# A change to a kernel

A Trainium2 kernel in raw Bass for eight cores. Each change is traced through the code before it is run; then its result is given, and at the end why.

## The inputs

From the reference program:

~~~python
D_MODEL = 2048
BATCH = 4
SEQ = 2048
DEPTH = 1
DEC_BATCH = 128
DEC_SEQ = 8
PAST_LEN = 8192
N_META = 16
HEAD_DIM = 64
ATTN_WIDTH = D_MODEL // 2
CONV_CH = D_MODEL - ATTN_WIDTH
N_HEADS = ATTN_WIDTH // HEAD_DIM
N_KV_HEADS = 4
GQA_GROUP = N_HEADS // N_KV_HEADS
KV_WIDTH = N_KV_HEADS * HEAD_DIM
IN_COLS = ATTN_WIDTH + 2 * KV_WIDTH + 2 * CONV_CH
WINDOW = 128
BLOCK = 128
ROPE_THETA = 500000.0
ROT_DIM = HEAD_DIM // 4
CONV_K = 31
D_FF = 4 * D_MODEL
RMS_EPS = 1e-6
LN_EPS = 1e-5
MASK_VALUE = -1e30
def setup_inputs(seed: int = 0) -> dict:
    key = jax.random.key(seed)
    ks = jax.random.split(key, 20)
    f32 = jnp.float32
    nrm = lambda k, shape, scale: jax.random.normal(k, shape, f32) * scale
    return {
        'x_prompt': nrm(ks[0], (BATCH, SEQ, D_MODEL), 1.0),
        'x_sample': nrm(ks[1], (DEC_BATCH, DEC_SEQ, D_MODEL), 1.0),
        'cache_k': nrm(ks[2], (DEPTH, DEC_BATCH, WINDOW, N_KV_HEADS, HEAD_DIM), 1.0),
        'cache_v': nrm(ks[3], (DEPTH, DEC_BATCH, WINDOW, N_KV_HEADS, HEAD_DIM), 1.0),
        'state_conv': nrm(ks[4], (DEPTH, DEC_BATCH, CONV_K - 1, CONV_CH), 0.5),
        'meta_tokens': nrm(ks[5], (N_META, D_MODEL), 1.0),
        'norm_mix': 1.0 + nrm(ks[6], (DEPTH, D_MODEL), 0.02),
        'w_in': nrm(ks[7], (DEPTH, D_MODEL, IN_COLS), D_MODEL ** -0.5),
        'attn_sinks': nrm(ks[8], (DEPTH, N_HEADS), 0.5),
        'w_dw': nrm(ks[9], (DEPTH, CONV_K, CONV_CH), CONV_K ** -0.5),
        'b_dw': nrm(ks[10], (DEPTH, CONV_CH), 0.02),
        'conv_ln_g': 1.0 + nrm(ks[11], (DEPTH, CONV_CH), 0.02),
        'conv_ln_b': nrm(ks[12], (DEPTH, CONV_CH), 0.02),
        'w_out': nrm(ks[13], (DEPTH, ATTN_WIDTH + CONV_CH, D_MODEL), (ATTN_WIDTH + CONV_CH) ** -0.5),
        'norm_mlp': 1.0 + nrm(ks[14], (DEPTH, D_MODEL), 0.02),
        'w_up': nrm(ks[15], (DEPTH, D_MODEL, D_FF), D_MODEL ** -0.5),
        'w_down': nrm(ks[16], (DEPTH, D_FF, D_MODEL), D_FF ** -0.5),
        'norm_final': 1.0 + nrm(ks[17], (D_MODEL,), 0.02),
    }
~~~

## The kernel

This version passes the check below. Parts that the changes do not touch are left out, as marked.

~~~python
import numpy as np
from contextlib import ExitStack
import concourse.bass as bass
import concourse.mybir as mybir
from concourse.bass_utils import run_bass_kernel_spmd
F32 = mybir.dt.float32
BF16 = mybir.dt.bfloat16
AF = mybir.ActivationFunctionType
ALU = mybir.AluOpType
D = 2048
NCORES = 8
HW = 616
def _a32(x):
    return (x + 31) // 32 * 32
def build_nc():
    nc = bass.Bass("TRN2", target_bir_lowering=False)
    def din(name, shape):
        return nc.dram_tensor(name, shape, F32, kind="ExternalInput").ap()
    def dout(name, shape):
        return nc.dram_tensor(name, shape, F32, kind="ExternalOutput").ap()
    xin = din("xin", [1280, D])
    ckT = din("ckT", [128, 16 * 2 * 128])
# ... lines 23 to 46 left out
    with es:
# ... lines 48 to 50 left out
        def alloc(name, shape, dtype, at=None):
# ... lines 52 to 60 left out
            if at is None:
                cur[0] = off + _a32(nbytes)
            return t
        def sem(name):
            return es.enter_context(nc.semaphore(name))
        xT = alloc("xT", [128, 16, 1280], BF16)
        KT = alloc("KT", [128, 2, 1280], BF16)
# ... lines 68 to 76 left out
        QT = alloc("QT", [128, 2, 9, 512], BF16)
        ATc = alloc("ATc", [128, 8, 1152], BF16)
        AT = alloc("AT", [128, 16, 1152], BF16, at=offs["QT"])
        W = [alloc("W%d" % i, [128, 16, 512], BF16) for i in range(2)]
# ... lines 81 to 112 left out
        UT = [alloc("UT%d" % i, [128, 1056 + HW], BF16, at=offs["gbc"] + i * 3360) for i in range(2)]
        sig = [alloc("sig%d" % i, [128, 416], F32, at=offs["xnb0"] + i * 1664) for i in range(2)]
        diag = [alloc("diag%d" % i, [128, 32, 32], BF16, at=offs["xnb0"] + 3328 + i * 2048) for i in range(2)]
        MT = alloc("MT", [128, 4, 1664], BF16, at=offs["ATc"])
        yb = alloc("yb", [128, 8, 384], BF16, at=offs["xnb0"])
# ... lines 118 to 125 left out
        PB = [es.enter_context(nc.psum_tensor("pb%d" % i, [128, 512], F32)) for i in range(4)]
        sc45 = es.enter_context(nc.psum_tensor("sc45", [128, 1024], F32))
        PB += [sc45[:, 0:512], sc45[:, 512:1024]]
        PB += [es.enter_context(nc.psum_tensor("pb%d" % i, [128, 512], F32)) for i in (6, 7)]
        S4 = sc45[:].rearrange("p (i j) -> p i j", j=256)
        def pbf(i):
            return PB[i][:].bitcast(BF16)[:, 0:512].rearrange("p (j t) -> p j t", j=4)
        def pbh(i):
            return PB[i][:].bitcast(BF16)
        s_pool = sem("s_pool")
        s_ident = sem("s_ident")
# ... lines 137 to 166 left out
        s_qt = sem("s_qt")
        s_qe = sem("s_qe")
        d_kvo = sem("d_kvo")
        s_gb = sem("s_gb")
        s_ga = sem("s_ga")
        s_sig = sem("s_sig")
        s_u = sem("s_u")
        d_hist = [sem("d_hist%d" % i) for i in range(2)]
        d_m = sem("d_m")
        s_diag = sem("s_diag")
        s_cm = sem("s_cm")
        s_y = sem("s_y")
        d_kc = sem("d_kc")
        d_vc = sem("d_vc")
# ... lines 181 to 197 left out
        s_uot = sem("s_uot")
# ... lines 199 to 210 left out
        s_t2 = sem("s_t2")
        s_silu = sem("s_silu")
        d_h = [sem("d_h%d" % i) for i in range(5)]
        s_om = sem("s_om")
        s_oh = sem("s_oh")
        s_um = sem("s_um")
        s_ur = sem("s_ur")
        s_ua = sem("s_ua")
        s_dm = sem("s_dm")
        s_dh = sem("s_dh")
        d_y = sem("d_y")
        wtiles = [("qkv", i) for i in (2, 0, 1)] + [("ab", i) for i in range(4)] + [("oa", 0), ("oa", 1), ("oc", 0), ("oc", 1)]
        for s_ in range(4):
            wtiles += [("up", s_, i) for i in range(4)] + [("down", s_, i) for i in range(4)]
        wcount = []
        tot = [0, 0]
        for t, wt in enumerate(wtiles):
            tot[t % 2] += 0 if t == 0 else 32 if wt[0] == "ab" else 16
            wcount.append(tot[t % 2])
        T_AB, T_OUT, T_MLP = 3, 7, 11
        wlast = [(s_qm, 10), (s_qm, 19), (s_qm, 28)] + [(s_ga, 6 * (i + 1)) for i in range(4)] + \
            [(s_om, 18 * (i + 1)) for i in range(4)]
        for s_ in range(4):
            wlast += [(s_um, 12 * (4 * s_ + i + 1)) for i in range(4)]
            wlast += [(s_dm, 9 * (4 * s_ + i + 1)) for i in range(4)]
        TG = [(96, 480), (480, 864), (864, 1280)]
        qitems = [(ti, b) for ti in (2, 0, 1) for b in range(0 if ti == 2 else 1, 10)]
        nq = len(qitems)
        n_copies = 0
        qc_after = []
        for (ti, b) in qitems:
            n_copies += 1 if ti < 2 else (3 if b in (8, 9) else 2)
            qc_after.append(n_copies)
        n_sums = 0
        ra_after = []
        for (ti, b) in qitems:
            n_sums += 4 if (ti == 2 and b in (8, 9)) else 2
            ra_after.append(n_sums)
        units = [(9, kvh) for kvh in range(4)] + \
            [(qbk, jp, ip) for qbk in range(1, 9) for jp in range(2) for ip in range(2)]
        NU = len(units)
        CP = (1, 2, 0)
        MID = []
        step = [0, 0]
        def half():
            MID.append(("h1" if step[1] == 0 else "h2", step[0], 0))
            step[0], step[1] = (step[0], 1) if step[1] == 0 else (step[0] + 1, 0)
        for c in range(8):
            MID.append(("d", c, 0))
            for tg in range(3):
                MID.append(("g", c, tg))
                half()
                if tg == 1 and c > 0:
                    MID.append(("c", c - 1, 2))
                elif tg == 2 and c > 0:
                    MID.append(("c", c - 1, 0))
                    half()
                MID.append(("v", c, tg))
                half()
            if c > 0:
                MID.append(("c", c - 1, 1))
                half()
            if 0 < c < 7:
                half()
        MID += [("s", 0, 0), ("s", 1, 0)]
        half()
        for fill in ("aa", "a", "a", "2a", "0", "a", "1", "a", "a"):
            for f in fill:
                MID.append(("a", sum(m[0] == "a" for m in MID), 0) if f == "a" else ("c", 7, int(f)))
            half()
        while step[0] < NU + 3:
            half()
        def uporder(s_, ft):
            if s_ == 0 and ft == 0:
                return [(fc, tg) for tg in range(3) for fc in range(4)]
            return [(fc, tg) for fc in range(4) for tg in range(3)]
        def Hview(ut):
            return ut[:, 1056:1664].rearrange("p (s j) -> p s j", j=38)
        def hb(b):
            return h[:, :, b - 1, :]
        LB = [(0, 1), (4, 5), (0, 1)]
        OUT = [(0, b) for b in (1, 2, 3, 4, 5, 6, 7, 9, 8)] + [(dg, b) for dg in range(1, 4) for b in range(1, 10)]
        OUT += [(dg, b) for dg in range(2) for b in range(1, 10)] + [(dg, b) for b in range(1, 10) for dg in (2, 3)]
        OB = [i % 3 if i < 8 else (2, 3, 6, 7)[i % 4] if i < 36 else i % 4 for i in range(72)]
        OP = [max([j for j in range(i) if OB[j] == OB[i]] + [-1]) for i in range(72)]
        LN_PE = {9 + 2 * j: (j // 2, j % 2) for j in range(6)}
        LN_DVE = {13: [("v", 0, 0)], 16: [("v", 1, 0)], 20: [("v", 2, 0)]}
        for j in range(12):
            LN_DVE.setdefault(13 + 2 * j, []).append(("c" if j < 6 else "s", (j % 6) // 2, j % 2))
        def dve_groups(n):
            return (0, 2) if n < 10 else (0,)
        def act_groups(n):
            return (1, 3) if n < 10 else (1, 2, 3)
        def evd_after(n):
            return 2 * (n + 1) if n < 10 else 20 + n - 9
        def eva_after(n):
            return 2 * (n + 1) if n < 10 else 20 + 3 * (n - 9)
        def wwait(e, t):
            e.wait_ge(d_w[t % 2], wcount[t])
        def pe_norm_tr(e, n, xb):
            e.wait_ge(s_xn, n + 1)
            for g in range(4):
                if n >= 1 and g in dve_groups(n - 1):
                    e.wait_ge(s_evd, evd_after(n - 2) + dve_groups(n - 1).index(g) + 1)
                elif n >= 1:
                    e.wait_ge(s_eva, eva_after(n - 2) + act_groups(n - 1).index(g) + 1)
                for j in range(4):
                    c = g * 4 + j
                    ins = e.transpose(pbf(4 + g)[:, j, :], xb[:, c * 128:(c + 1) * 128], ident[:])
                ins.then_inc(s_tr, 1)
# ... lines 321 to 340 left out
                e.wait_ge(s_w0[q], 1)
                for qi in range(2):
                    if q == 0:
                        e.wait_ge(s_evd, 2 * (qi + 1))
                        e.wait_ge(s_eva, 2 * (qi + 1))
                    for kc in range(4 * q, 4 * q + 4):
                        ins = e.matmul(PB[qi][:], xT[:, kc, qi * 128:(qi + 1) * 128], W[0][:, kc, :],
                                       start=(kc == 0), stop=(kc == 15))
                    if q == 3:
                        ins.then_inc(s_qm, 1)
        def pe_qkv_tr(e, qi):
            ti, b = qitems[qi]
            k, k3 = qi % 2, qi % 3
            e.wait_ge(s_ra, ra_after[qi])
            if qi >= 2:
                e.wait_ge(s_qe, qi - 1)
            for i in range(4 if ti < 2 else 2):
                ins = e.transpose(pbf(2 + k)[:, i, :], qb[k3][:, i * 128:(i + 1) * 128], ident[:])
            ins.then_inc(s_qt, 1)
        def pe_gate(e, c, tg):
            t0, t1_ = TG[tg]
            i = 3 * c + tg
            Wt = W[(T_AB + c // 2) % 2]
            wwait(e, T_AB + c // 2)
            if i >= 2:
                e.wait_ge(s_u, i - 1)
            else:
                e.wait_ge(s_qc, qc_after[-1])
                e.wait_ge(s_rm, 2 * nq)
                e.wait_ge(s_qe, nq)
            o = 256 + (c % 2) * 128
            for kc in range(16):
                ins = e.matmul(PB[(2 * i) % 3][:, 0:t1_ - t0], Wt[:, kc, o:o + 128], xT[:, kc, t0:t1_],
                               start=(kc == 0), stop=(kc == 15))
            ins.then_inc(s_gb, 1)
        def pe_value(e, c, tg):
            t0, t1_ = TG[tg]
            i = 3 * c + tg
            Wt = W[(T_AB + c // 2) % 2]
            if i >= 1:
                e.wait_ge(s_sig, i)
            o = (c % 2) * 128
            for kc in range(16):
                ins = e.matmul(PB[(2 * i + 1) % 3][:, 0:t1_ - t0], Wt[:, kc, o:o + 128], xT[:, kc, t0:t1_],
                               start=(kc == 0), stop=(kc == 15))
            ins.then_inc(s_ga, 1)
        def pe_conv(e, c, g):
            bank, dg = PB[3], diag[c % 2]
            e.wait_ge(s_diag, c + 1)
            e.wait_ge(d_m, 256 * (c + 1))
            if 3 * c + CP[g] > 0:
                e.wait_ge(s_y, 3 * c + CP[g])
            else:
                e.wait_ge(s_qe, nq)
            if c == 7:
                e.wait_ge(s_uop, 2)
            for m in range(8):
                for q in range(4):
                    if g < 2:
                        o = g * 512 + 4 * m
                        out, rhs = bank[32 * q:32 * q + 32, 0:512], MT[:, q, o:o + 512]
                    else:
                        out = bank[32 * q:32 * q + 32, 0:128].rearrange("p (s t) -> p s t", t=8)
                        rhs = MT[:, q, 1054:1662].rearrange("p (s j) -> p s j", j=38)[:, :, 4 * m:4 * m + 8]
                    ins = e.matmul(out, dg[:, 4 * m + q, :], rhs, start=(m == 0), stop=(m == 7),
                                   tile_position=(0, 32 * q))
            ins.then_inc(s_cm, 1)
        def pe_scores(e, a):
            qbk = units[a][0]
            if a >= 1:
                e.wait_ge(s_ex, a)
            else:
                e.wait_ge(s_evd, 20)
                e.wait_ge(s_eva, 20)
                e.wait_ge(s_qe, nq)
                e.wait_ge(d_kc, 16)
            if qbk < 9:
                _, jp, ip = units[a]
                for i in range(2):
                    for x in range(2):
                        r = slice(64 * x, 64 * x + 64)
                        ins = e.matmul(S4[:, 2 * x + i, :], QT[r, jp, qbk - 1, (2 * ip + i) * 128:(2 * ip + i) * 128 + 128],
                                       KT[r, jp, (qbk - 1) * 128:(qbk + 1) * 128], start=True, stop=True)
            else:
                kvh = units[a][1]
                jp, h0 = kvh // 2, (kvh % 2) * 64
                for i in range(4):
                    q_i = QT[h0:h0 + 64, jp, 8, i * 128:(i + 1) * 128]
                    e.matmul(S4[:, i, 128:256], q_i, KT[h0:h0 + 64, jp, 1152:1280], start=True, stop=True)
                    for s4 in range(4):
                        ins = e.matmul(S4[32 * s4:32 * s4 + 32, i, 0:128], q_i[:, 32 * s4:32 * s4 + 32],
                                       KcT[h0:h0 + 64, 4 * i + s4, jp, :], start=True, stop=True,
                                       tile_position=(h0, 32 * s4))
            ins.then_inc(s_sc, 1)
        def pe_ptr(e, a):
            pb = Pb[a % 2]
            e.wait_ge(s_ex, a + 1)
            if a >= 1:
                e.wait_ge(s_pe, a)
            for j in range(8 if units[a][0] == 9 else 4):
                ins = e.transpose(pbh(6)[:, j * 128:(j + 1) * 128], pb[:, j % 4, (j // 4) * 128:(j // 4) * 128 + 128],
                                  ident[:])
            ins.then_inc(s_pt, 1)
# ... lines 444 to 463 left out
        def pe_otr(e, a):
            ob = Ob[a % 2][:].rearrange("p i d -> p (i d)")
            e.wait_ge(s_ob, a + 1)
            if a >= 1:
                e.wait_ge(s_at, a)
            for k in range(2):
                ins = e.transpose(pbh(7)[:, 528 + k * 128:656 + k * 128], ob[:, k * 128:(k + 1) * 128], ident[:])
            ins.then_inc(s_ot, 1)
        def pe_step(e, what, n):
            if what == "h1":
                if n < NU:
                    pe_scores(e, n)
            else:
                if 0 <= n - 1 < NU:
                    pe_ptr(e, n - 1)
                if 0 <= n - 3 < NU:
                    pe_otr(e, n - 3)
                if 0 <= n - 2 < NU:
                    pe_values(e, n - 2)
        def pe_states(e, prompt):
            e.wait_ge(s_u, 24)
            if prompt:
                e.wait_ge(s_y, 21)
            n, c0 = (32, 0) if prompt else (128, 32)
            for half_ in range(2):
                for j in range(4):
                    ins = e.transpose(PB[2 * prompt + half_][0:n, j * 128:(j + 1) * 128],
                                      uf[:, half_ * 4 + j, c0:c0 + n], identf[:])
                ins.then_inc(s_uot, 1)
        def pe_ln(e, tg, q):
            if tg == 0:
                e.wait_ge(s_oh, 8)
            elif tg == 1:
                e.wait_ge(s_ex, NU)
            elif q == 0:
                e.wait_ge(s_mean, 1)
            else:
# ... lines 501 to 505 left out
        def pe_out(e, i):
# ... lines 507 to 509 left out
            if i < 2:
                e.wait_ge(s_uos, i + 1)
            elif i == 2:
                e.wait_ge(s_uop, 1)
            if i < 8:
                e.wait_ge(s_at, 4 if b == 9 else 4 + 4 * b)
            elif i == 8:
                e.wait_ge(s_at, NU)
                e.wait_ge(s_pe, NU)
                e.wait_ge(s_y, 24)
            if OP[i] >= 0:
                e.wait_ge(s_oh, OP[i] + 1)
# ... lines 522 to 533 left out
        def pe_up(e, s_, ft, q):
# ... lines 535 to 537 left out
            wwait(e, tile)
            if s_ == 0 and ft == 0:
                e.wait_ge(s_evd, evd_after(9 + 3 * (tg + 1)))
                e.wait_ge(s_eva, eva_after(9 + 3 * (tg + 1)))
# ... lines 542 to 565 left out
        def pe_program(e):
# ... lines 567 to 570 left out
            e.wait_ge(s_ident, 1)
            for i in range(nq + 3):
                if i == 2:
                    pe_qkv_first(e)
                if i < 10:
                    pe_norm_tr(e, i, xnb_a[i % 3])
                if 2 <= i - 1 < nq:
                    pe_qkv_proj(e, i - 1)
                if 0 <= i - 3 < nq:
                    pe_qkv_tr(e, i - 3)
            for what, c, tg in MID:
                if what == "g":
                    pe_gate(e, c, tg)
                elif what == "v":
                    pe_value(e, c, tg)
                elif what == "c":
                    pe_conv(e, c, tg)
                elif what in ("h1", "h2"):
                    pe_step(e, what, c)
                elif what == "s":
                    pe_states(e, c)
                elif what == "a":
                    pe_out(e, c)
            for i in range(8, 72):
# ... lines 595 to 597 left out
                dg, b = OUT[i]
                if i >= 54 and dg == 3 and b >= 3:
                    pe_norm_tr(e, 10 + b - 3, xnb_b[(b - 2) % 3])
            for s_ in range(4):
                for ft in range(4):
                    for q in range(12):
                        pe_up(e, s_, ft, q)
                        if s_ == 0 and ft == 0 and q in (1, 2):
                            pe_norm_tr(e, 16 + q, xnb_b[(7 + q) % 3])
                for dg in range(4):
                    for b in range(1, 10):
                        pe_down(e, s_, dg, b)
        def act_x_block(e, b):
            sc = 2 * b
            e.wait_ge(d_xs[b % 4], 16 * (b // 4 + 1))
            if b >= 3:
                e.wait_ge(s_tr, 4 * (b - 2))
            e.activation(out=xnb_a[b % 3][:], in_=xs[b % 4][:], func=AF.Square, scale=float(1.0 / np.sqrt(D)),
                         accum_out=stat[:, sc:sc + 1]).then_inc(s_sq, 1)
            e.wait_ge(s_sq, b + 1)
            e.activation(out=stat[:, sc + 1:sc + 2], in_=stat[:, sc:sc + 1], func=AF.Sqrt,
                         bias=1e-6).then_inc(s_sqrt, 1)
        def act_sq_part(e, n, blk, dg, scr):
            if n >= 2:
                e.wait_ge(s_sqp, n - 1)
            e.activation(out=scr, in_=h[:, dg, blk - 1, :], func=AF.Square, scale=float(1.0 / np.sqrt(D)),
                         accum_out=sqp[:, 9 * (n // 36) + blk - 1, dg:dg + 1]).then_inc(s_sqp, 1)
        def act_sqrt(e, n, sc):
            e.wait_ge(s_ms, n - 9)
            e.activation(out=stat[:, sc + 1:sc + 2], in_=stat[:, sc:sc + 1], func=AF.Sqrt,
                         bias=1e-6).then_inc(s_sqrt, 1)
        def act_norm_ev(e, n, dst, blk):
            for g in act_groups(n):
                e.wait_ge(s_tr, 4 * n + g + 1)
                e.activation(out=dst[:, g * 4:(g + 1) * 4, blk * 128:(blk + 1) * 128], in_=pbf(4 + g),
                             func=AF.Copy).then_inc(s_eva, 1)
        def act_qkv_copy(e, qi):
            ti, b = qitems[qi]
            k, k3 = qi % 2, qi % 3
            bank = PB[k]
            e.wait_ge(s_qm, qi + 1)
            if qi >= 3:
                e.wait_ge(s_qt, qi - 2)
            if ti < 2:
                e.activation(out=qb[k3][:].rearrange("p (i u d) -> p u i d", u=2, d=64),
                             in_=bank[:].rearrange("p (u i d) -> p u i d", u=2, d=64),
                             func=AF.Copy).then_inc(s_qc, 1)
            else:
                e.activation(out=qb[k3][:, 0:256], in_=bank[:, 0:256], func=AF.Copy).then_inc(s_qc, 1)
                e.activation(out=Vg[:, b, :, 0:64], in_=bank[:, 256:512].rearrange("p (h d) -> p h d", d=64),
                             func=AF.Copy).then_inc(s_qc, 1)
                if b in (8, 9):
                    e.activation(out=kvf[k][:], in_=bank[:], func=AF.Copy).then_inc(s_qc, 1)
        def act_qkv_ev(e, qi):
            ti, b = qitems[qi]
            src = pbf(2 + qi % 2)
            e.wait_ge(s_qt, qi + 1)
            if ti < 2:
                e.wait_ge(s_xn, 10)
                e.wait_ge(s_sq, 10)
            if ti < 2 and b < 9:
                ins = e.activation(out=QT[:, ti, b - 1, :].rearrange("p (i t) -> p i t", i=4), in_=src, func=AF.Copy)
            elif ti < 2:
                ins = e.activation(out=QT[:, ti, 8, :].rearrange("p (s i t) -> p i s t", i=4, t=8),
                                   in_=src.rearrange("p i (s t) -> p i s t", t=8), func=AF.Copy)
            else:
                ins = e.activation(out=KT[:, :, b * 128:(b + 1) * 128], in_=src[:, 0:2, :], func=AF.Copy)
            ins.then_inc(s_qe, 1)
        def act_gate(e, c, tg):
            i = 3 * c + tg
            n = TG[tg][1] - TG[tg][0]
            e.wait_ge(s_gb, i + 1)
            if i >= 2:
                e.wait_ge(s_u, i - 1)
            else:
                e.wait_ge(s_tr, 40)
                e.wait_ge(s_xn, 10)
            e.activation(out=sig[i % 2][:, 0:n], in_=PB[(2 * i) % 3][:, 0:n], func=AF.Tanh,
                         scale=0.5).then_inc(s_sig, 1)
        def act_exp(e, a):
            k = a % 2
# ... lines 679 to 690 left out
        def act_ln(e, tg, q):
            src = yT[:, :, tg * 384:(tg + 1) * 384]
            if tg == 0:
                e.wait_ge(s_y, 24)
                if q == 1:
                    e.wait_ge(d_m, 2048)
            else:
                e.wait_ge(s_lm, 2 * tg + q - 1)
            if q == 0:
                e.activation(out=yb[:], in_=src, func=AF.Copy).then_inc(s_yb, 1)
            else:
                e.activation(out=ysq[:], in_=src, func=AF.Square).then_inc(s_yb, 1)
        def act_mean(e, tg):
            e.wait_ge(s_lm, 2 * tg + 1)
            e.activation(out=mean[tg][:], in_=PB[LB[tg][0]][:, 0:384], func=AF.Identity,
                         scale=1.0 / 1024).then_inc(s_mean, 1)
        def act_rstd(e, tg):
            e.wait_ge(s_var, tg + 1)
            e.activation(out=rstd[tg][:], in_=rstd[tg][:], func=AF.Ln, bias=1e-5).then_inc(s_ln, 1)
            e.wait_ge(s_ln, tg + 1)
            e.activation(out=rstd[tg][:], in_=rstd[tg][:], func=AF.Exp, scale=-0.5).then_inc(s_rstd, 1)
        def act_silu(e, tg, c):
            c0, c1 = tg * 384, (tg + 1) * 384
            e.wait_ge(s_t2, 2 * tg + c // 4 + 1)
            if tg == 0 and c == 0:
                e.wait_ge(s_cm, 24)
            e.activation(out=ATc[:, c, c0:c1], in_=yT[:, c, c0:c1], func=AF.Silu, scale=convp[:, c, 1:2],
                         bias=convp[:, c, 2:3]).then_inc(s_silu, 1)
        def act_program(e):
            for j in range(nq + 6):
                if 0 <= j - 4 < nq:
                    act_qkv_copy(e, j - 4)
                if j == 2:
# ... lines 724 to 726 left out
                    e.activation(out=W[0][:, 8:12, :], in_=wst[2][:], func=AF.Copy).then_inc(s_w0[2], 1)
                elif 4 <= j <= 11:
                    act_norm_ev(e, j - 2, xT, j - 2)
                if j < 10:
                    act_x_block(e, j)
                if 0 <= j - 6 < nq:
                    act_qkv_ev(e, j - 6)
            for what, c, tg in MID:
                if what == "g":
                    act_gate(e, c, tg)
                elif what == "h1" and c < NU:
                    act_exp(e, c)
                elif what == "s" and c == 0:
                    for half_ in range(2):
                        e.wait_ge(s_uot, half_ + 1)
# ... lines 742 to 757 left out
            for i in range(36, 72):
                dg, b = OUT[i]
                e.wait_ge(s_oh, i + 1)
                act_sq_part(e, i - 36, b, dg, sqscr[i % 2][:])
                if dg == 2 and b >= 4:
                    act_norm_ev(e, 10 + b - 4, xT2, b - 4)
                if dg == 3:
# ... lines 765 to 787 left out
        def g4():
            return gbc[:].rearrange("p (d n) -> p d n", d=4)
        def dve_norm(e, n, src, dst, sc, gain):
            rs = stat[:, sc + 1:sc + 2]
            e.wait_ge(s_sqrt, n + 1)
            e.reciprocal(rs, rs).then_inc(s_rc, 1)
            e.wait_ge(s_rc, n + 1)
            e.scalar_tensor_tensor(out=dst, in0=src, scalar=rs, in1=gain, op0=ALU.mult,
                                   op1=ALU.mult).then_inc(s_xn, 1)
        def dve_norm_end(e, blk):
            n = 18 + blk
            rs = stat[:, 41 + 2 * blk:42 + 2 * blk]
            e.wait_ge(s_sqrt, n + 1)
            e.reciprocal(rs, rs).then_inc(s_rc, 1)
            e.wait_ge(s_rc, n + 1)
            e.wait_ge(s_hg, 18 + blk)
            hq = h[:, 3, blk - 1, :]
            e.scalar_tensor_tensor(out=hq, in0=hq, scalar=rs, in1=gbc[:, 1536:2048], op0=ALU.mult,
                                   op1=ALU.mult).then_inc(s_xn, 1)
            hv = h[:, 0:3, blk - 1, :] if blk < 9 else h[:, 2, 8, :]
            e.tensor_scalar(hv, hv, rs, None, op0=ALU.mult).then_inc(s_xn, 1)
        def dve_ms(e, n, blk, sc):
            e.wait_ge(s_sqp, 18 + 2 * blk if n < 19 else 63 + blk)
            e.tensor_reduce(out=stat[:, sc:sc + 1], in_=sqp[:, n - 10, :], op=ALU.add,
                            axis=mybir.AxisListType.X).then_inc(s_ms, 1)
        def dve_norm_ev(e, n, dst, blk):
            for g in dve_groups(n):
                e.wait_ge(s_tr, 4 * n + g + 1)
                e.tensor_copy(dst[:, g * 4:(g + 1) * 4, blk * 128:(blk + 1) * 128], pbf(4 + g)).then_inc(s_evd, 1)
        def dve_rope(e, qi):
            ti, b = qitems[qi]
            k, k3 = qi % 2, qi % 3
            nh = 8 if ti < 2 else 4
            outp = ti == 2 and b in (8, 9)
            psrc = PB[k][:, 0:64 * nh].rearrange("p (h d) -> p h d", d=64)
            r = rt[k][:].rearrange("p a b -> p (a b)").rearrange("p (h a d) -> p h a d", a=2, d=16)[:, 0:nh]
# ... lines 824 to 836 left out
            else:
# ... lines 838 to 840 left out
                for dst in [qb[k3][:, 0:256]] + ([kvf[k][:, 0:256]] if outp else []):
                    dv = dst.rearrange("p (h d) -> p h d", d=64)
                    dsts.append([dv[:, :, 0:8], dv[:, :, 8:16]])
            for do in dsts:
                for j in range(2):
                    e.tensor_tensor(out=do[j], in0=ra[j], in1=rb[j], op=ALU.add).then_inc(s_ra, 1)
        def dve_consts(e):
            e.wait_ge(s_pool, 3)
            e.tensor_copy(ident[:], identf[:]).then_inc(s_ident, 1)
            e.tensor_reduce(out=pat[:], in_=identf[:].rearrange("p (a i) -> p i a", i=32), op=ALU.add,
                            axis=mybir.AxisListType.X).then_inc(s_pat, 1)
            e.wait_ge(s_pat, 1)
            e.tensor_scalar(pat[:], pat[:], 0.5, None, op0=ALU.mult).then_inc(s_pat, 1)
            for q in range(4):
                e.wait_ge(s_gm, q + 1)
                e.tensor_copy(gbc[:, q * 512:(q + 1) * 512], PB[q][:]).then_inc(s_gc, 1)
        def dve_diag(e, c):
            if c == 0:
                e.wait_ge(d_convp, 16)
                e.wait_ge(d_convw, 16)
                e.wait_ge(s_pat, 2)
                e.wait_ge(s_tr, 40)
            if c >= 2:
                e.wait_ge(s_cm, 3 * (c - 1))
            e.tensor_tensor(out=diag[c % 2][:], in0=pat[:].unsqueeze(1).to_broadcast([128, 32, 32]),
                            in1=convw[:, c, :].unsqueeze(2).to_broadcast([128, 32, 32]),
                            op=ALU.mult).then_inc(s_diag, 1)
        def dve_u(e, c, tg):
            t0, t1_ = TG[tg]
            n = t1_ - t0
            i = 3 * c + tg
            ut, sg, ba = UT[c % 2], sig[i % 2], PB[(2 * i + 1) % 3]
            if tg == 0 and c >= 2:
                e.wait_ge(d_m, 256 * (c - 1))
            if tg == 2:
                e.wait_ge(d_hist[c % 2], 16 * (c // 2 + 1))
                hv = Hview(ut)[:, :, 0:30]
                e.tensor_scalar(hv, hv, 2.0, None, op0=ALU.mult)
            e.wait_ge(s_ga, i + 1)
            e.wait_ge(s_sig, i + 1)
            if tg < 2:
                e.scalar_tensor_tensor(out=ut[:, t0 - 96:t1_ - 96], in0=sg[:, 0:n], scalar=1.0, in1=ba[:, 0:n],
                                       op0=ALU.add, op1=ALU.mult).then_inc(s_u, 1)
            else:
                e.scalar_tensor_tensor(out=ut[:, 768:1056], in0=sg[:, 0:288], scalar=1.0, in1=ba[:, 0:288],
                                       op0=ALU.add, op1=ALU.mult)
                e.scalar_tensor_tensor(out=Hview(ut)[:, :, 30:38],
                                       in0=sg[:, 288:416].rearrange("p (s t) -> p s t", t=8), scalar=1.0,
                                       in1=ba[:, 288:416].rearrange("p (s t) -> p s t", t=8),
                                       op0=ALU.add, op1=ALU.mult)
                e.scalar_tensor_tensor(out=uf[:, c, :], in0=sg[:, 256:416], scalar=1.0, in1=ba[:, 256:416],
                                       op0=ALU.add, op1=ALU.mult).then_inc(s_u, 1)
        def dve_y(e, c, g):
            bank, n = PB[3], 512 if g < 2 else 128
            e.wait_ge(s_cm, 3 * c + CP[g] + 1)
            if c == 0 and g == 2:
                e.wait_ge(d_kvo, 34 * 16)
                e.wait_ge(s_qt, nq)
            elif c == 4 and g == 2:
                e.wait_ge(s_sc, 4)
                e.wait_ge(s_pv, 4)
            e.tensor_scalar(yT[:, c, g * 512:g * 512 + n], bank[:, 0:n], convp[:, c, 0:1], None,
                            op0=ALU.add).then_inc(s_y, 1)
        def q22(t):
            return t[:].rearrange("p (x i) -> p x i", x=2)
        def dve_max(e, a):
            qbk = units[a][0]
            k = a % 2
            e.wait_ge(s_sc, a + 1)
            if a == 0:
                e.wait_ge(d_masks, 16)
                e.wait_ge(d_sink, 16)
                e.tensor_scalar(nsnk[:], snk[:], -1.0, None, op0=ALU.mult).then_inc(s_nsk, 1)
                e.wait_ge(s_nsk, 1)
            if qbk < 9:
                if qbk == 1:
                    e.tensor_tensor(out=S4[:, :, 0:128], in0=S4[:, :, 0:128],
                                    in1=masks[:, 0, :].unsqueeze(1).to_broadcast([128, 4, 128]),
                                    op=ALU.add).then_inc(s_mk, 1)
                    e.wait_ge(s_mk, a + 1)
                e.copy_predicated(S4[:, :, 0:128],
                                  masks[:, 1, :].bitcast(mybir.dt.uint16).unsqueeze(1).to_broadcast([128, 4, 128]),
                                  S4[:, :, 128:256]).then_inc(s_mg, 1)
                e.wait_ge(s_mg, a - 3)
                _, jp, ip = units[a]
                sin = S4[:, :, 0:128]
                sk4 = nsnk[:, 8 * jp:8 * jp + 8].rearrange("p (x i) -> p x i", x=2)[:, :, 2 * ip:2 * ip + 2]
            else:
                e.tensor_tensor(out=S4[:, :, :], in0=S4[:, :, :],
                                in1=masks[:, 4:12, :].rearrange("p (i u) j -> p i (u j)", u=2),
                                op=ALU.add).then_inc(s_mk, 1)
                e.wait_ge(s_mk, a + 1)
                kvh = units[a][1]
                sin = S4[:, :, :]
                sk4 = nsnk[:, 16 + kvh:17 + kvh].unsqueeze(2).to_broadcast([128, 2, 2])
            e.tensor_reduce(out=mx[k][:], in_=sin, op=ALU.max, axis=mybir.AxisListType.X).then_inc(s_rx, 1)
            e.wait_ge(s_rx, a + 1)
            if a >= 2:
                e.wait_ge(s_ex, a - 1)
            e.scalar_tensor_tensor(out=q22(negm[k]), in0=q22(mx[k]), scalar=-0.125, in1=sk4, op0=ALU.mult,
# ... lines 941 to 945 left out
        def dve_pt(e, a):
# ... lines 947 to 951 left out
            if units[a][0] == 9:
                e.tensor_copy(pt[:].rearrange("p u i t -> p (u i t)"), pbh(6)).then_inc(s_pe, 1)
                return
            e.tensor_tensor(out=pt[:, 1, :, :], in0=src, in1=masks[:, 2, :].unsqueeze(1).to_broadcast([128, 4, 128]),
                            op=ALU.mult)
# ... lines 957 to 971 left out
        def dve_oev(e, a):
# ... lines 973 to 977 left out
            if qbk < 9:
                _, jp, ip = units[a]
                e.tensor_copy(QT[:, jp, qbk - 1, :].rearrange("p (x i t) -> p x i t", x=2, i=2)[:, :, ip, :],
                              ot.rearrange("p (x t) -> p x t", x=2)).then_inc(s_at, 1)
                return
            kvh = units[a][1]
            jp, ho = kvh // 2, (kvh % 2) * 256
# ... lines 985 to 993 left out
        def dve_step(e, what, n):
            if what == "h1":
                if n < NU:
                    dve_max(e, n)
            else:
                if 0 <= n - 1 < NU:
                    dve_pt(e, n - 1)
                if 0 <= n - 2 < NU:
                    dve_onorm(e, n - 2)
                if 0 <= n - 3 < NU:
                    dve_oev(e, n - 3)
        def dve_var(e, tg):
            e.wait_ge(s_mean, tg + 1)
            e.tensor_tensor(out=rstd[tg][:], in0=mean[tg][:], in1=mean[tg][:], op=ALU.mult).then_inc(s_msq, 1)
            e.wait_ge(s_lm, 2 * tg + 2)
            e.wait_ge(s_msq, tg + 1)
            e.scalar_tensor_tensor(out=rstd[tg][:], in0=PB[LB[tg][1]][:, 0:384], scalar=1.0 / 1024, in1=rstd[tg][:],
                                   op0=ALU.mult, op1=ALU.subtract).then_inc(s_var, 1)
        def dve_center(e, tg, half_):
            yv = yT[:, 4 * half_:4 * half_ + 4, tg * 384:(tg + 1) * 384]
            e.wait_ge(s_mean, tg + 1)
            e.wait_ge(s_yb, 2 * tg + 2)
            e.tensor_tensor(out=yv, in0=yv, in1=mean[tg][:].unsqueeze(1).to_broadcast([128, 4, 384]),
                            op=ALU.subtract).then_inc(s_t1, 1)
        def dve_scale(e, tg, half_):
            yv = yT[:, 4 * half_:4 * half_ + 4, tg * 384:(tg + 1) * 384]
            e.wait_ge(s_t1, 2 * tg + half_ + 1)
            e.wait_ge(s_rstd, tg + 1)
            e.tensor_tensor(out=yv, in0=yv, in1=rstd[tg][:].unsqueeze(1).to_broadcast([128, 4, 384]),
                            op=ALU.mult).then_inc(s_t2, 1)
        def dve_out(e, i):
            dg, b = OUT[i]
            hv = h[:, dg, b - 1, :]
            if i == 0:
                e.wait_ge(d_h[0], 16)
            elif i == 4:
                e.wait_ge(d_h[4], 16)
            elif i < 36 and b == 1:
                e.wait_ge(d_h[dg], 16)
            elif i >= 36:
                e.wait_ge(s_oh, OUT.index((dg, b)) + 1)
            e.wait_ge(s_om, i + 1)
            e.tensor_tensor(out=hv, in0=hv, in1=PB[OB[i]][:], op=ALU.add).then_inc(s_oh, 1)
        def dve_w0(e, q):
            e.wait_ge(d_w0[q], 16)
            e.tensor_copy(W[0][:, 4 * q:4 * q + 4, :], wst[q][:]).then_inc(s_w0[q], 1)
        def dve_program(e):
            dve_consts(e)
            for j in range(nq + 4):
                if 0 <= j - 4 < nq:
                    dve_rope(e, j - 4)
                if j == 2:
# ... lines 1046 to 1048 left out
                    dve_w0(e, 3)
                elif 4 <= j <= 11:
                    dve_norm_ev(e, j - 2, xT, j - 2)
                if j < 10:
                    if j == 0:
                        e.wait_ge(s_gc, 4)
                    dve_norm(e, j, xs[j % 4][:], xnb_a[j % 3][:], 2 * j, gbc[:])
            for what, c, tg in MID:
                if what == "d":
                    dve_diag(e, c)
                elif what == "v":
                    dve_u(e, c, tg)
                elif what == "c":
                    dve_y(e, c, tg)
                elif what in ("h1", "h2"):
                    dve_step(e, what, c)
                elif what == "s" and c == 1:
                    for half_ in range(2):
                        e.wait_ge(s_uot, 3 + half_)
                        e.tensor_scalar(uop[:, half_ * 512:(half_ + 1) * 512], PB[2 + half_][0:32, :], 0.5, None,
                                        op0=ALU.mult).then_inc(s_uop, 1)
                elif what == "a":
                    dve_out(e, c)
            for i in range(8, 72):
                dg, b = OUT[i]
                if i >= 54 and dg == 3 and b >= 4:
                    dve_norm_ev(e, 10 + b - 4, xT2, b - 4)
                dve_out(e, i)
                for what, tg, half_ in LN_DVE.get(i, ()):
                    if what == "v":
                        dve_var(e, tg)
                    elif what == "c":
                        dve_center(e, tg, half_)
                    else:
                        dve_scale(e, tg, half_)
                if i >= 54 and dg == 3:
                    if b >= 2:
                        if b == 2:
                            e.wait_ge(d_gbc, 16)
                        elif b >= 5:
                            e.wait_ge(s_tr, 4 * (10 + b - 4))
                        dve_norm(e, 10 + b - 2, hb(b - 1), xnb_b[(b - 1) % 3][:].rearrange(
# ... lines 1091 to 1095 left out
            for s_ in range(4):
                for n in range(48 * s_, 48 * s_ + 48):
# ... lines 1098 to 1100 left out
                    e.wait_ge(s_ur, n + 1)
                    if n % 48 == 0 and s_ > 0:
                        e.wait_ge(s_dm, 36 * s_)
                    elif n == 0:
                        e.wait_ge(s_om, 72)
                    e.tensor_tensor(out=AT[:, ft * 4 + fc, tg * 384:(tg + 1) * 384], in0=r[:], in1=r[:],
# ... lines 1107 to 1109 left out
                for dg in range(4):
                    for b in range(1, 10):
# ... lines 1112 to 1116 left out
                        e.tensor_tensor(out=hv, in0=hv, in1=PB[6 + i % 2][:], op=ALU.add).then_inc(s_dh, 1)
                        if s_ == 3 and dg == 3:
                            if 2 <= b <= 8:
                                dve_norm_end(e, b - 1)
# ... lines 1121 to 1124 left out
        def pool_load_w(e, t):
# ... lines 1126 to 1128 left out
            if wt[0] == "ab":
                for part, c0 in ((0, 1536 + 256 * wt[1]), (1, 2560 + 256 * wt[1])):
                    e.dma_start(out=W[k][:, :, part * 256:(part + 1) * 256],
                                in_=w_in[:, c0:c0 + 256].rearrange("(kc p) n -> p kc n", p=128)).then_inc(d_w[k], 16)
                return
            if wt[0] in ("oa", "oc"):
                r0 = 0 if wt[0] == "oa" else 1024
                e.dma_start(out=W[k][:].rearrange("p (c u) n -> p c (u n)", u=2),
                            in_=w_out[r0:r0 + 1024, 1024 * wt[1]:1024 * wt[1] + 1024].rearrange(
                                "(c p) n -> p c n", p=128)).then_inc(d_w[k], 16)
                return
            wd, r0, c0 = {"qkv": (w_in, 0, 512 * wt[-1]),
                          "up": (w_up, 0, wt[1] * 2048 + 512 * wt[-1]),
# ... lines 1142 to 1144 left out
        def pool_hist(e, c):
            if c >= 2:
                e.wait_ge(d_m, 256 * (c - 1))
            e.dma_start(out=UT[c % 2][:, 1056:1056 + HW], in_=stT[:, c, :]).then_inc(d_hist[c % 2], 16)
        def pool_gain(e, dg):
            if dg == 0:
                e.wait_ge(d_gbc, 32)
            for b in range(1, 10):
                hv = h[:, dg, b - 1, :]
                e.wait_ge(s_sqp, 36 + 9 * dg + b)
                e.tensor_tensor(out=hv, in0=hv, in1=gbc[:, dg * 512:(dg + 1) * 512], op=ALU.mult).then_inc(s_hg, 1)
        def pool_program(e):
            e.memset(onesf[:], 1.0).then_inc(s_pool, 1)
            e.memset(identf[:], 0.0).then_inc(s_pool, 1)
            e.wait_ge(s_pool, 2)
            e.affine_select(identf[:], identf[:], pattern=[[-1, 128]], compare_op=ALU.not_equal, fill=1.0, base=0,
                            channel_multiplier=1).then_inc(s_pool, 1)
            e.memset(ones[:], 1.0).then_inc(s_pool, 1)
# ... lines 1163 to 1182 left out
            for t in range(7, len(wtiles)):
                pool_load_w(e, t)
                if t >= len(wtiles) - 2:
                    pool_gain(e, t - len(wtiles) + 2)
            pool_gain(e, 2)
        def sp_shift(e, c):
            e.wait_ge(s_u, 3 * c + 3)
            if c >= 1:
                e.wait_ge(s_cm, 3 * c)
            for q in range(4):
                for a_ in range(4):
                    e.dma_start(out=MT[32 * a_:32 * a_ + 32, q, :],
                                in_=UT[c % 2][32 * q:32 * q + 32, 2 + a_:1666 + a_]).then_inc(d_m, 16)
        def sp_h(e, dg, b0, b1, sem_):
            e.dma_start(out=h[:, dg, b0 - 1:b1 - 1, :], in_=xin[b0 * 128:b1 * 128, dg * 512:(dg + 1) * 512].rearrange(
                "(b p) n -> p b n", p=128)).then_inc(sem_, 16)
        def sp_program(e):
            e.dma_start(out=grow[:], in_=gains_d[0:1, :]).then_inc(d_grow, 16)
            e.dma_start(out=xs[0][:], in_=xin[0:128, :]).then_inc(d_xs[0], 16)
            e.dma_start(out=xs[1][:], in_=xin[128:256, :]).then_inc(d_xs[1], 16)
            for b, q in ((None, 0), (None, 1), (None, 2), (2, 3), (3, None)):
                if b is not None:
                    e.dma_start(out=xs[b][:], in_=xin[b * 128:(b + 1) * 128, :]).then_inc(d_xs[b], 16)
                if q is not None:
                    e.dma_start(out=wst[q][:].rearrange("p a b -> p (a b)"), in_=w_kv[q]).then_inc(d_w0[q], 16)
            e.dma_start(out=ropecs[:].rearrange("p a b c -> p (a b c)"), in_=ropecs_d).then_inc(d_rope, 16)
            e.dma_start(out=convp[:].rearrange("p a b -> p (a b)"), in_=convp_d).then_inc(d_convp, 16)
            e.dma_start(out=convw[:].rearrange("p a b -> p (a b)"), in_=convw_d).then_inc(d_convw, 16)
            e.dma_start(out=snk[:], in_=sinks_d).then_inc(d_sink, 16)
            for b in range(4, 10):
                e.wait_ge(s_xn, b - 3)
                e.dma_start(out=xs[b % 4][:], in_=xin[b * 128:(b + 1) * 128, :]).then_inc(d_xs[b % 4], 16)
            e.wait_ge(s_ra, ra_after[8])
            e.dma_start(out=nkp_o, in_=kvf[0][:, 0:256]).then_inc(d_kvo, 16)
            e.dma_start(out=nvp_o, in_=kvf[0][:, 256:512]).then_inc(d_kvo, 16)
            e.wait_ge(s_ra, ra_after[9])
            for s_ in range(16):
                st9 = kvf[1][s_ * 8:(s_ + 1) * 8, :]
                e.dma_start(out=nks_o[s_, 120:128, :], in_=st9[:, 0:256]).then_inc(d_kvo, 16)
                e.dma_start(out=nvs_o[s_, 120:128, :], in_=st9[:, 256:512]).then_inc(d_kvo, 16)
            for c in range(8):
                if c == 7:
                    e.wait_ge(s_ga, 24)
                    sp_h(e, 0, 1, 5, d_h[0])
                    sp_h(e, 0, 5, 10, d_h[4])
                sp_shift(e, c)
            sp_h(e, 1, 1, 10, d_h[1])
            e.wait_ge(s_uos, 2)
            for s_ in range(16):
                e.dma_start(out=ncs_o[s_, 22:30, :], in_=uo[s_ * 8:(s_ + 1) * 8, :]).then_inc(d_ncs, 16)
            e.wait_ge(s_uop, 2)
            e.dma_start(out=ncp_o, in_=uop[:]).then_inc(d_ncp, 16)
            e.wait_ge(s_sc, NU)
            e.wait_ge(s_pv, NU)
            sp_h(e, 2, 1, 10, d_h[2])
            e.wait_ge(s_ot, NU)
            e.wait_ge(d_ncs, 256)
            e.wait_ge(d_ncp, 16)
            sp_h(e, 3, 1, 10, d_h[3])
            e.wait_ge(s_lm, 6)
            e.dma_start(out=gbc[:], in_=gains_d[1].partition_broadcast(128)).then_inc(d_gbc, 16)
            wwait(e, T_MLP + 2)
            e.dma_start(out=nks_o[:, 0:120, :], in_=ck_raw[:, 8:128, :]).then_inc(d_raw, 16)
            wwait(e, T_MLP + 4)
            e.dma_start(out=nvs_o[:, 0:120, :], in_=cv_raw[:, 8:128, :]).then_inc(d_raw, 16)
            wwait(e, T_MLP + 6)
            e.dma_start(out=ncs_o[:, 0:22, :], in_=st_raw[:, 8:30, :]).then_inc(d_raw, 16)
            e.wait_ge(s_xn, 19)
            e.dma_start(out=gbc[:], in_=gains_d[2].partition_broadcast(128)).then_inc(d_gbc, 16)
            for b in range(1, 9):
                e.wait_ge(s_xn, 19 + 2 * b)
                e.dma_start(out=y_o[(b - 1) * 128:b * 128, :].rearrange("p (d n) -> p d n", d=4),
                            in_=hb(b)).then_inc(d_y, 16)
            for q in (3, 2):
                e.wait_ge(s_xn, 39 - q)
                e.dma_start(out=y_o[1024:1152, q * 512:(q + 1) * 512], in_=h[:, q, 8, :]).then_inc(d_y, 16)
            e.wait_ge(d_raw, 48)
            e.wait_ge(d_kvo, 34 * 16)
            e.wait_ge(d_ncs, 256)
            e.wait_ge(d_ncp, 16)
            e.wait_ge(d_y, 176)
        with nc.Block() as block:
            @block.tensor
            def _(e):
                pe_program(e)
            @block.scalar
            def _(e):
                act_program(e)
            @block.vector
            def _(e):
                dve_program(e)
            @block.gpsimd
            def _(e):
                pool_program(e)
            @block.sync
            def _(e):
                sp_program(e)
    return nc
_NC_CACHE = {}
def _consts(hf):
# ... lines 1283 to 1302 left out
    for g in range(4):
        m[:, 4 + 2 * g] = np.where(j > (q % 8), f32(0.0), f32(-1e30))
        m[:, 5 + 2 * g] = np.where(((j // 8) == 4 * g + q // 32) & ((j % 8) <= (q % 8)), f32(0.0), f32(-1e30))
    return ropecs, m.reshape(128, 12 * 128)
def kernel(x_prompt, x_sample, cache_k, cache_v, state_conv, meta_tokens, norm_mix, w_in, attn_sinks,
           w_dw, b_dw, conv_ln_g, conv_ln_b, w_out, norm_mlp, w_up, w_down, norm_final):
# ... lines 1309 to 1324 left out
    rows = np.tile(np.repeat(np.arange(4), 8), 4)
# ... lines 1326 to 1334 left out
    for c in range(NCORES):
# ... lines 1336 to 1351 left out
        sp[:, :, 0:608].reshape(128, 8, 16, 38)[:, :, :, 0:30] = st.reshape(16, 30, 8, 128).transpose(3, 2, 0, 1)
        in_maps.append({
            "xin": xin, "ckT": ckT, "cvK": cvK,
            "ck_raw": np.ascontiguousarray(ck.reshape(16, 128, 256)),
# ... lines 1356 to 1361 left out
    R = res.results
# ... lines 1363 to 1370 left out
    for c in range(NCORES):
# ... lines 1372 to 1381 left out
        ncs[0, 16 * c:16 * (c + 1)] = r["ncs"]
    return (y_prompt, y_sample, nkp, nvp, ncp, nks, nvs, ncs)
~~~

## The check

Each version is built for the chip and then run in the instruction-level simulator with its race detector on. The run must end, and the outputs must be finite and agree with the reference within bounds. A version can fail by a data race, a semaphore race, a deadlock, NaN or inf, wrong values, a read of memory that it has not written, or a refusal by the build. The simulator fills memory that was never written with NaN and refuses most reads of bytes that still belong to an earlier tile. The race detector takes semaphore waits and drains, with what follows from them, as order. Queue order serves between TensorE's matmuls and transposes, except in the row-tile case below; on another engine it does not order a compute instruction's write after an earlier compute instruction's read, whatever the distance. It also counts as data races, when nothing orders them, two engines on one PSUM bank and 32-partition quadrant, reads included; two matmuls from different row tiles of one tiling mode into one bank and quadrant; and two Pool instructions in which different Q7 cores both read or both write the same 16 partitions, the cores being counted from each operand's start partition. A wait on an engine's compute instruction covers its earlier compute instructions. Most reads of SBUF or PSUM bytes last written under another tensor's name are refused, padding included.

## Change 1, to the kernel above

~~~diff
--- before.py
+++ after.py
@@ -249,7 +249,11 @@
         units = [(9, kvh) for kvh in range(4)] + \
             [(qbk, jp, ip) for qbk in range(1, 9) for jp in range(2) for ip in range(2)]
         NU = len(units)
-        CP = (1, 2, 0)
+        def CB(c, g):
+            if c == 7:
+                return PB[(3, 3, 3)[g]]
+            return PB[3] if g < 2 or c == 6 else PB[2 * (3 * c + 5) % 3]
+        CP = (0, 1, 2)
         MID = []
         step = [0, 0]
         def half():
@@ -260,9 +264,7 @@
             for tg in range(3):
                 MID.append(("g", c, tg))
                 half()
-                if tg == 1 and c > 0:
-                    MID.append(("c", c - 1, 2))
-                elif tg == 2 and c > 0:
+                if tg == 2 and c > 0:
                     MID.append(("c", c - 1, 0))
                     half()
                 MID.append(("v", c, tg))
@@ -270,11 +272,11 @@
             if c > 0:
                 MID.append(("c", c - 1, 1))
                 half()
-            if 0 < c < 7:
+                MID.append(("c", c - 1, 2))
+                if c == 7:
+                    MID += [("s", 0, 0), ("s", 1, 0)]
                 half()
-        MID += [("s", 0, 0), ("s", 1, 0)]
-        half()
-        for fill in ("aa", "a", "a", "2a", "0", "a", "1", "a", "a"):
+        for fill in ("aa", "a", "a", "a", "a0", "a", "1", "2a", ""):
             for f in fill:
                 MID.append(("a", sum(m[0] == "a" for m in MID), 0) if f == "a" else ("c", 7, int(f)))
             half()
@@ -379,20 +381,27 @@
             Wt = W[(T_AB + c // 2) % 2]
             if i >= 1:
                 e.wait_ge(s_sig, i)
+            if tg == 0 and c >= 2:
+                e.wait_ge(s_y, 3 * c - 3)
             o = (c % 2) * 128
             for kc in range(16):
                 ins = e.matmul(PB[(2 * i + 1) % 3][:, 0:t1_ - t0], Wt[:, kc, o:o + 128], xT[:, kc, t0:t1_],
                                start=(kc == 0), stop=(kc == 15))
             ins.then_inc(s_ga, 1)
         def pe_conv(e, c, g):
-            bank, dg = PB[3], diag[c % 2]
+            bank, dg = CB(c, g), diag[c % 2]
             e.wait_ge(s_diag, c + 1)
             e.wait_ge(d_m, 256 * (c + 1))
-            if 3 * c + CP[g] > 0:
-                e.wait_ge(s_y, 3 * c + CP[g])
-            else:
-                e.wait_ge(s_qe, nq)
-            if c == 7:
+            if c < 7:
+                if g == 2 and c < 6:
+                    e.wait_ge(s_sig, 3 * c + 6)
+                    e.wait_ge(s_y, 3 * c)
+                elif 3 * c + g > 0:
+                    e.wait_ge(s_y, 3 * c + g)
+                else:
+                    e.wait_ge(s_qe, nq)
+            else:
+                e.wait_ge(s_y, 21 + g)
                 e.wait_ge(s_uop, 2)
             for m in range(8):
                 for q in range(4):
@@ -891,12 +900,12 @@
                 e.scalar_tensor_tensor(out=uf[:, c, :], in0=sg[:, 256:416], scalar=1.0, in1=ba[:, 256:416],
                                        op0=ALU.add, op1=ALU.mult).then_inc(s_u, 1)
         def dve_y(e, c, g):
-            bank, n = PB[3], 512 if g < 2 else 128
-            e.wait_ge(s_cm, 3 * c + CP[g] + 1)
-            if c == 0 and g == 2:
+            bank, n = CB(c, g), 512 if g < 2 else 128
+            e.wait_ge(s_cm, 3 * c + g + 1)
+            if c == 0 and g == 0:
                 e.wait_ge(d_kvo, 34 * 16)
                 e.wait_ge(s_qt, nq)
-            elif c == 4 and g == 2:
+            elif c == 4 and g == 0:
                 e.wait_ge(s_sc, 4)
                 e.wait_ge(s_pv, 4)
             e.tensor_scalar(yT[:, c, g * 512:g * 512 + n], bank[:, 0:n], convp[:, c, 0:1], None,
@@ -1221,11 +1230,10 @@
                 e.dma_start(out=nks_o[s_, 120:128, :], in_=st9[:, 0:256]).then_inc(d_kvo, 16)
                 e.dma_start(out=nvs_o[s_, 120:128, :], in_=st9[:, 256:512]).then_inc(d_kvo, 16)
             for c in range(8):
-                if c == 7:
-                    e.wait_ge(s_ga, 24)
-                    sp_h(e, 0, 1, 5, d_h[0])
-                    sp_h(e, 0, 5, 10, d_h[4])
                 sp_shift(e, c)
+            e.wait_ge(s_ga, 24)
+            sp_h(e, 0, 1, 5, d_h[0])
+            sp_h(e, 0, 5, 10, d_h[4])
             sp_h(e, 1, 1, 10, d_h[1])
             e.wait_ge(s_uos, 2)
             for s_ in range(16):
~~~

### Trace

1. Hunks in order.
 - `CB(c, g)` is new and picks the conv bank; `CP` becomes `(0, 1, 2)`.
 - MID: conv group 2 of chunk c-1 moves from after `g(c,1)` to after conv group 1. The states move inside the loop at c == 7. The tail fill strings change.
 - `pe_value` gains `s_y >= 3*c - 3` for tg 0, c >= 2.
 - `pe_conv` gets its bank from `CB` and new waits on `s_sig` and `s_y`.
 - `dve_y` reads `CB`, counts `s_cm` as 3c+g+1, and moves its two special waits from g == 2 to g == 0.
 - `sp_program`: the two `sp_h(e, 0, ...)` loads and the `s_ga` wait move behind shift 7.

2. `CB` values. For c == 7 the bank is 3. For g < 2 or c == 6 it is 3. Otherwise `2 * (3 * c + 5) % 3` = (6c+10)%3 = 1 for every c from 0 to 5. So only conv(c,2), c = 0..5, leaves bank 3, and it always goes to `PB[1]`. Gate i uses (2i)%3 and value i uses (2i+1)%3. Gate 3c+5, which is tg 2 of chunk c+1, uses bank 1; value 3c+5 uses bank 2.

3. New MID order for chunk c >= 1: d, g0, half, v0, half, g1, half, v1, half, g2, half, conv(c-1,0), half, v2, half, conv(c-1,1), half, conv(c-1,2), half. Conv groups therefore issue as 0, 1, 2, and the tail gives "a0", "1", "2a", again 0, 1, 2. `s_cm` reaches 3c+g+1 exactly at conv(c,g). DVE walks the same list, so y(c,g) makes `s_y` 3c+g+1.

4. Does conv(c,2) hit bank 1 while ACT still reads gate 3c+5 from it? It waits `s_sig >= 3*c + 6`, which is `act_gate` number 3c+5 counted from one. With c = 0 the wait is 6, gate 5, bank 10%3 = 1. With c = 5 it is 21, gate 20, bank 40%3 = 1. The DVE reader of bank 1 before that is u(3c+3), from value bank (6c+7)%3 = 1. Gate 3c+5 already waited `s_u >= 3c+4`. Both earlier readers are finished.

5. Who uses bank 1 after conv(c,2)? Gate 3c+6 has bank 0; value 3c+6 has bank 1. Value 3c+6 is tg 0 of chunk c+2, whose new wait is `s_y >= 3*(c+2) - 3` = 3c+3, the count of y(c,2). First case: conv(0,2), then `pe_value(2,0)` waiting 3. Middle: conv(3,2), then `pe_value(5,0)` waiting 12. Last: conv(5,2), then `pe_value(7,0)` waiting 18. Each wait matches its DVE read, so PE write and DVE read of bank 1 do not overlap.

6. Does the change of tiling mode in bank 1 matter? Conv uses `tile_position=(0, 32 * q)` with K = 128, so only column tiles and a single row tile at 0. Gate and value use the full array. TensorE starts and completes matmuls in program order, as the Trainium skill's page on TensorE: Matmul & The Clock Gate states. Conv's `start=(m == 0)` clears the bank for one quadrant at a time, and each quadrant has its own group. No other group is open in bank 1 at that point, because gate 3c+5 has stopped and value 3c+6 starts afresh.

7. Bank 3 between groups. conv(c,0) waits `s_y >= 3c`, conv(c,1) waits 3c+1, conv(6,2) waits 20. Its previous reader, y(c-1,1), has count 3c-1; y(c,0) has 3c+1; y(6,1) has 20. The first conv of all is now (0,0), which takes the `s_qe >= nq` branch, so the ACT reads of the QKV transposes in bank 3 are over. conv(0,2) meets `wait_ge(s_y, 0)`, a wait of zero, which is true at once; zero-valued waits are an ordinary form in a loop's first trip.

8. Chunk 7 and the states. PE order is conv(6,1), half, conv(6,2), states 0 on banks 0 and 1, states 1 on banks 2 and 3. `s_u >= 24` ends the last readers of banks 0 to 2. y(5,2) on bank 1 was covered at value 21. `s_y >= 21` for states 1 is y(6,2), before it in DVE's list. conv(7,g) waits `s_y >= 21 + g` and `s_uop >= 2`, so DVE has emptied bank 3 of the state rows.

9. Can the tail lock up? Halves before the fills: 6 for chunk 0 and 9 for each of 7 chunks, 69, unchanged from the old list. The "a" entries count 2+1+1+1+1+1+0+1 = 8, i = 0..7, as before. `pe_out` 5 (b = 6) moves to fill 4 and needs `s_at >= 28`; 6 (b = 7) moves to fill 5 and needs 32. Unit 31 is evacuated in step 34's h2, half 69, emitted after fill 0. So 32 is reached before. Item 7 needs 4. `dve_oev` and part of `pe_out` are not fully printed; the printed waits suffice for this order. Banks for i < 8 are 0 to 2, with `OP` waits, away from conv's bank 3; item 8's `s_y >= 24` guards bank 3's reuse by item 9.

10. SP move. shift 7 needs `s_u >= 24` and `s_cm >= 21`, that is conv(6,2), ahead of every "a". Then come `s_ga >= 24` and the h loads. `dve_out(0)` waits `d_h[0]`, and nothing in shift 7 depends on `dve_out`. conv(7,0) waits d_m 2048, from shift 7 alone. The h load only gains predecessors, so its order against xT's readers is not weakened.

11. Could the later conv(c,2) upset single-buffered MT or diag? `sp_shift(c)` waits `s_cm >= 3c`, all three groups of c-1, so MT is not overwritten early. conv(c,0) comes one chunk later and waits `d_m` 256(c+1). `dve_diag(c)` waits `s_cm >= 3*(c - 1)`, chunk c-2 complete, and conv(c-2,2) sits at the end of chunk c-1 before `d` of chunk c. For c = 2 that is `s_cm >= 3`, issued by PE at the end of chunk 1; DVE's own y(0,2) needs it too.

12. The moved `dve_y` waits. For c = 0 the first y is now g = 0, and it carries `d_kvo` 544 and `s_qt >= nq`; later groups follow on DVE. For c = 4, `s_sc >= 4` and `s_pv >= 4` are also on the first y. `pe_values` 3 falls in step 5, while y(4,0) follows more than 40 halves, so no circle. yb over sig and diag starts after `s_y >= 24`, and `act_silu` over MT after `s_cm >= 24`, totals that still mean everything.

13. Weighing: every count tested agrees with the new group order, and no circular wait appears. The riskiest new access is conv(c,2) in bank 1. It is closed in front by `e.wait_ge(s_sig, 3 * c + 6)` and behind by `e.wait_ge(s_y, 3 * c - 3)` in `pe_value`. The forecast is a pass, the remaining doubt lying in left-out lines.

Verdict before the run: it passes the check (chance of passing: 90 in 100).

### Result

The version passed the check.

## Why change 1 passed

A near version failed with a data race:

~~~text
PsumBankConflict: PSUM bank conflict (core 0): DVE READ(pb1) and the earlier PE WRITE(pb1) both use PSUM bank 1, partitions 0-31, and nothing orders them: the earlier instruction is PE instruction #2866 and engine DVE is only synchronized with PE instructions through #2858.
Prior Instruction I-3578 :  PE Matmult out=[dt.float32@pb1_set+384:[[512, 128], [1, 128]]] in=[dt.float32@identf_68_set:[[128, 128], [1, 128]], dt.float32@uf_46_set+1152:[[1280, 128], [1, 128]]] start_tensor_calc=True stop_tensor_calc=True is_transpose=True tile_size=(128, 128) tile_position=(0, 0)  update:S[s_uot]++1
[cut]
~~~

From that version to this one:

~~~diff
--- before.py
+++ after.py
@@ -253,5 +253,5 @@
             if c == 7:
                 return PB[(3, 3, 3)[g]]
-            return PB[3] if g < 2 else PB[2 * (3 * c + 5) % 3]
+            return PB[3] if g < 2 or c == 6 else PB[2 * (3 * c + 5) % 3]
         CP = (0, 1, 2)
         MID = []
@@ -394,5 +394,5 @@
             e.wait_ge(d_m, 256 * (c + 1))
             if c < 7:
-                if g == 2:
+                if g == 2 and c < 6:
                     e.wait_ge(s_sig, 3 * c + 6)
                     e.wait_ge(s_y, 3 * c)
~~~

The most delicate spot is chunk 6, group 2. In MID its conv is followed at once by `MID += [("s", 0, 0), ("s", 1, 0)]`. `pe_states(e, 0)` transposes into `PB[0]` and `PB[1]` after only `e.wait_ge(s_u, 24)`; the `s_y` wait of 21 belongs to the prompt call, which writes `PB[2]` and `PB[3]`.

The near version put that conv in `PB[2 * (3 * c + 5) % 3]`, for c = 6 46 % 3 = 1. So `dve_y(6, 2)` read pb1 while the states wrote it, with nothing between. The printed write fits: `identf`, `uf` at 1152 = 7·160 + 32, out at column 384, the last of eight transposes. That the reader is `dve_y(6, 2)` follows from the diff, which moves no other VectorE read and removes the fault. That #2858 is the last matmul of its conv is likely: 2866 − 2858 = 8.

`if g < 2 or c == 6` keeps the group in bank 3, where `pe_states(e, 1)` waits for `s_y` 21, its own read. `if g == 2 and c < 6` sends it to `e.wait_ge(s_y, 3 * c + g)`, 20, the read of group 1. The conflict rule comes from the message and agrees with the Trainium skill's page on PSUM. A chip run is not run.

The trace in hindsight. The forecast was right. Step 8 decided it, resting on step 2: conv(6,2) is in bank 3, `s_u` 24 and the value wait of 18 free banks 0 to 2, and `s_y` 21 precedes the states in bank 3. It did not point out that the sample states have no wait on y(6,2), and step 13 named the c = 0 to 5 groups as riskiest.

Two statements are false. Step 4: `act_gate` 3c+5 is numbered from zero, not "counted from one"; counted from one it is 3c+6, the value that the wait names. Step 10: "waits d_m 2048, from shift 7 alone"; each shift adds 16·16 = 256, so 2048 is the sum of all eight, shift 7 giving the last 256. In step 11 "single-buffered" holds for `MT` only; `diag` has two buffers, picked by `c % 2`.

Step 9 leaned on left-out parts of `dve_oev` and `pe_out`, step 12 on `pe_values`; the pass settles both for the simulator.

To carry over. When a conv group moves to another PSUM bank, check the boundary trip: list what TensorE writes next into that bank and whether that writer, not only the loop's usual one, waits for the VectorE read.
